# A change to a kernel

A Trainium2 kernel in raw Bass. Each change is traced through the code before it is run; then its result is given, and at the end why.

## The inputs

From the reference program:

~~~python
D_MODEL = 1024
BATCH = 1
SEQ = 256
DEPTH = 1
RET_HEADS = 4
RET_DK = 128
RET_DV = 256
RET_CHUNK = 128
ROPE_BASE = 10000.0
ATT_PATTERNS = ((128, 1), (512, 4), (2048, 16))
ATT_GROUPS = 3
ATT_HEADS_PER_GROUP = 4
ATT_HEADS = ATT_GROUPS * ATT_HEADS_PER_GROUP
ATT_DH = 128
ATT_QBLOCK = 128
REL_BUCKETS = 32
REL_MAX_EXACT = REL_BUCKETS // 2
REL_MAX_DIST = 2048
N_EXPERTS = 32
TOP_K = 4
D_EXPERT = D_MODEL
SWIGLU_LIMIT = 7.0
SWIGLU_ALPHA = 1.702
MOE_BLOCK = 128
EPS = 1e-6
GN_EPS = 1e-5
RET_QK_W = RET_HEADS * RET_DK
RET_V_W = RET_HEADS * RET_DV
ATT_W = ATT_HEADS * ATT_DH
ATT_OUT_W = ATT_HEADS_PER_GROUP * ATT_DH
IN_SPLITS = (RET_QK_W, RET_QK_W, RET_V_W, RET_V_W, ATT_W, ATT_W, ATT_W, D_MODEL, D_MODEL)
IN_W = 9728
DEPTH_2 = 2
N_MIXERS = 2
HEAD_DIM = 64
N_MIX_HEADS = 12
W_MIX = N_MIX_HEADS * HEAD_DIM
N_MEM_HEADS = 4
W_MEM = N_MEM_HEADS * HEAD_DIM
N_MEM = 256
GMLP_CHUNK = 128
MOBA_BLOCK = 256
MOBA_TOPK = 3
MOBA_Q_BLOCK = 64
LN_EPS = 1e-5
def setup_inputs(seed=0):
    out = dict(first_inputs(seed))
    for name, value in second_inputs(seed + 1).items():
        if name != "x":
            out[name + "_2"] = value
    return out
def setup_inputs(seed=0):
    import zlib
    import numpy as np
    out = dict(_drawn_inputs(seed))
    spreads = {}
    factors = {'g_mix': 4.208,
     'rel_bias': 5.609,
     'g_ffn': 3.565,
     'b_router': 5.51,
     'b_mlp1': 8.0,
     'b_mlp2': 45.157,
     'g_final': 2.715,
     'a_ln_v_g_2': 89.906,
     'a_ln_v_b_2': 91.574,
     'a_b_s_2': 8.948,
     'mem_2': 2.758,
     'w_mem_kv_2': 2.694}
    for name, (base, spread) in spreads.items():
        noise = np.random.default_rng([zlib.crc32(name.encode()), seed]).standard_normal(out[name].shape)
        drawn = base * np.exp(spread * noise) if base else spread * noise
        out[name] = __import__('jax').numpy.asarray(drawn.astype(out[name].dtype))
    for name, factor in factors.items():
        out[name] = (out[name] * factor).astype(out[name].dtype)
    return out
~~~

## The kernel

This version passes the check below. Parts that the changes do not touch are left out, as marked.

~~~python
import math
from contextlib import ExitStack
import numpy as np
import concourse.bass as bass
from concourse import mybir
FP32 = mybir.dt.float32
F32R = mybir.dt.float32r
I32 = mybir.dt.int32
ALU = mybir.AluOpType
ACT = mybir.ActivationFunctionType
AX = mybir.AxisListType
P = 128
S = 256
T = S // P
D = 1024
KC = D // P
N = 512
# ... lines 18 to 22 left out
E = 32
# ... lines 24 to 28 left out
HEADS, DH = 12, 64
# ... lines 30 to 36 left out
BANKS = 8
WIDE = 256
UNIT = SLOT // 2
BUFFERS = 4
# ... lines 41 to 69 left out
    half = RDK // 2
# ... lines 71 to 90 left out
class Job:
    def __init__(self, name, by, slots, units):
        self.name, self.by, self.slots, self.units = name, by, slots, units
        self.twin_before = None
        self.index = self.bank = self.freed = self.before = self.hi = None
        self.apart, self.ahead = False, 1
class Jobs:
    def __init__(self, banks):
        self.banks, self.turn = list(banks), 0
        self.list, self.by_name, self.counts, self.last_in = [], {}, {"act": 0, "dve": 0}, {}
        self.jobs = self.highs = self.parts = self.taken = 0
        self.slots, self.units, self.released, self.raw_released = [], [], {}, {}
# ... lines 103 to 113 left out
        for part in range(parts):
# ... lines 115 to 118 left out
    def rows(self, w, col, n=N):
        per = SLOT // n
        total = w.shape[0] // P
        return [self._slot("rows", w[P * k:P * min(k + per, total), col:col + n].rearrange("(k p) n -> p k n", p=P)) for k in range(0, total, per)]
# ... lines 123 to 126 left out
    def add(self, name, by, slots=(), bank=None, high=False, twin=False):
        job = Job(name, by, list(slots), [u for q in slots for u in self.slots[q][2]])
        job.index = self.jobs
        self.jobs += 1
        if bank is None:
            if twin:
                self.turn += self.turn % 2
            bank = self.banks[self.turn % len(self.banks)]
            self.turn += 2 if twin else 1
        job.bank, job.before = bank, self.last_in.get(bank)
# ... lines 137 to 141 left out
        job.freed = self.counts[by]
        if high:
            self.highs += 1
            job.hi = self.highs
        self.list.append(job)
        self.by_name[name] = job
        self._release(job)
        return job
    def pair(self, name, by, slots, apart=False, ahead=1):
        for t in range(T):
            job = self.add(f"{name}t{t}", by, slots)
            job.apart, job.ahead = apart, ahead
    def piece(self, name, by, slots):
        job = Job(name, by, list(slots), [])
# ... lines 156 to 162 left out
        job.freed = self.taken
# ... lines 164 to 178 left out
    def full(self, name):
        return self.by_name[name].index + 1
    def sequence(self):
        passed, later = 0, []
        head = [n for n, job in enumerate(self.list) if (job.name == self.opens if self.opens else 0 in job.units)][0]
# ... lines 184 to 187 left out
        raw = [n for n, job in enumerate(self.list[:head]) if job.slots]
# ... lines 189 to 191 left out
        for n, job in enumerate(self.list):
# ... lines 193 to 197 left out
            if n == head:
                for u in range(2, BUFFERS):
                    yield from split(u)
            before, after = job.units, []
            if job.apart:
                shared = len(job.units) - BUFFERS
                if job.name[-1] == "0":
                    before = job.units[:shared]
                else:
                    before, after = job.units[shared:shared + job.ahead], job.units[shared + job.ahead:]
            for u in (*later, *before) if job.units else before:
                if u == passed:
                    passed += 1
                    if u + BUFFERS < len(self.units):
                        yield from split(u + BUFFERS)
# ... lines 213 to 216 left out
class Stream:
    def __init__(self, nc, sem, jobs, ring, ring_slots, high, low, here=(), aside=()):
        self.aside, self.aside_here = list(aside), sem("aside_here") if aside else None
        self.nc, self.jobs, self.ring, self.ring_slots, self.high, self.low = nc, jobs, ring, ring_slots, high, low
        self.full, self.part, self.taken = sem("full"), sem("part_done"), sem("slot_taken")
# ... lines 222 to 224 left out
        self.hi_ready, self.lo_ready = sem("hi_ready"), sem("lo_ready")
# ... lines 226 to 228 left out
    def wait_freed(self, eng, name):
        job = self.jobs.by_name[name]
        eng.wait_ge(self.freed[job.by], job.freed)
# ... lines 232 to 246 left out
    def load(self, sp, q):
        kind, src, _ = self.jobs.slots[q]
        if self.aside_of(q) is None and q >= self.ring_slots:
# ... lines 250 to 253 left out
            else:
                sp.wait_ge(self.lo_ready, self.jobs.slots[old][2][-1] + 1)
        k, n = src.shape[1], src.shape[2]
        sp.dma_start(self.slot(q)[:, 0:k * n].rearrange("p (k n) -> p k n", n=n), src).then_inc(self.here_of(q)[0], 16)
    def views(self, u):
        q, part, chunks, n = self.jobs.units[u]
        if self.jobs.slots[q][0] == "wide":
            raw = self.slot(q).rearrange("p (k n) -> p k n", k=KC)[:, :, P * part:P * part + P]
            return raw, *(b[:, u % BUFFERS, :].rearrange("p (k n) -> p k n", k=KC) for b in (self.high, self.low))
        raw = self.slot(q)[:, UNIT * part:UNIT * part + chunks * n]
        return raw, self.high[:, u % BUFFERS, 0:chunks * n], self.low[:, u % BUFFERS, 0:chunks * n]
    def split_high(self, act, u):
        raw, hi, _ = self.views(u)
        self.wait_here(act, self.jobs.units[u][0])
        if u >= BUFFERS:
            self.wait_tensor(act, self.jobs.released[u - BUFFERS])
        self.nc.scalar.copy(hi, raw).then_inc(self.hi_ready, 1)
    def split_low(self, dve, u):
        raw, hi, lo = self.views(u)
        dve.wait_ge(self.hi_ready, u + 1)
        self.nc.vector.tensor_tensor(lo, raw, hi.bitcast(FP32), ALU.subtract).then_inc(self.lo_ready, 1)
    def start(self, pe, job):
        if job.before is not None:
            pe.wait_ge(self.freed[job.before.by], job.before.freed)
        if job.twin_before is not None:
            pe.wait_ge(self.freed[job.twin_before.by], job.twin_before.freed)
    def natural(self, pe, jobs, outs, xh, xl, ready=None, part=slice(None), opened=0, only=None, second_tile=None):
        units = jobs[0].units
        total = sum(self.jobs.units[u][2] for u in units)
        shared = len(units) - BUFFERS if jobs[0].apart else len(units)
# ... lines 284 to 288 left out
        for u, tiles, final in passes:
            _, _, chunks, n = self.jobs.units[u]
            pe.wait_ge(self.lo_ready, u + 1)
# ... lines 292 to 296 left out
            for c in range(chunks):
                if u == units[0] and only is not None and c == only:
                    return
                if u == units[0] and c < opened:
                    k += 1
                    continue
                hi, lo = (b[:, u % BUFFERS, n * c:n * c + n] for b in (self.high, self.low))
                for t in tiles:
                    s = slice(P * t, P * t + P)
                    self.nc.tensor.matmul(outs[t], xh[:, k, s], hi, start=k == 0, stop=False)
                    self.nc.tensor.matmul(outs[t], xh[:, k, s], lo, start=False, stop=False)
                    last = self.nc.tensor.matmul(outs[t], xl[:, k, s], hi, start=False, stop=k == total - 1)
# ... lines 309 to 313 left out
    def transposed(self, pe, job, bank, xh, xl, opened=0, only=None):
        for a, u in enumerate(job.units):
            pe.wait_ge(self.lo_ready, u + 1)
            for k in range(opened if a == 0 else 0, KC):
                if only is not None and k == only:
                    return
                out = bank[:, S * a:S * a + S]
                hi, lo = (b[:, u % BUFFERS, P * k:P * k + P] for b in (self.high, self.low))
                self.nc.tensor.matmul(out, hi, xh[:, k, :], start=k == 0, stop=False)
# ... lines 323 to 328 stand in the diff
            for k in range(KC):
                hi, lo = (b[:, u % BUFFERS, P * k:P * k + P] for b in (self.high, self.low))
                out = banks[:, N * a:N * a + N]
                if k:
                    self.nc.tensor.matmul(out[:, 0:S], lo, both[:, k, 0], start=False, stop=False)
                last = self.nc.tensor.matmul(out, hi, both[:, k].rearrange("p h s -> p (h s)"), start=k == 0, stop=k == KC - 1)
                if k == 0:
                    self.nc.tensor.matmul(out[:, 0:S], lo, both[:, k, 0], start=False, stop=False)
# ... lines 337 to 359 left out
def keep_busy(nc, M, bank, n):
    common = M["common"]
    for _ in range(n):
        nc.tensor.matmul(bank[:, 0:2 * P], common[:, 0:P], common[:, 0:2 * P], start=True, stop=True)
# ... lines 364 to 374 left out
def mixer(nc, M, A, scratch):
    x_sb, bank, small = M["x"], M["bank"], M["small"]
# ... lines 377 to 385 left out
    M = dict(M, mixer=ctx.enter_context(nc.sbuf_tensor("mixer_consts", [P, TABLE_W["mixer"]], FP32)))
    ring = ctx.enter_context(nc.sbuf_tensor("mixer_ring", [P, RING_MIX * SLOT], FP32))
    high = ctx.enter_context(nc.sbuf_tensor("mixer_w_hi", [P, BUFFERS, UNIT], F32R))
    low = ctx.enter_context(nc.sbuf_tensor("mixer_w_lo", [P, BUFFERS, UNIT], F32R))
# ... lines 390 to 428 left out
    jobs = Jobs(range(BANKS - 1))
# ... lines 430 to 446 left out
        for half in range(2):
# ... lines 448 to 453 left out
    def column(g, k):
        job = jobs.by_name["col1" if g else "col0a" if k < 4 else "col0b"]
        n = k if g else k % 4
        return job, bank[job.bank][:, n:n + 1]
    for name, col in (("rq", 0), ("rk", 512), ("rv0", 1024), ("rv1", 1536)):
        jobs.pair(name, "dve" if name in ("rq", "rk") else "act", jobs.rows(w_in, col))
# ... lines 460 to 463 left out
    for n in range(2):
        jobs.pair(f"rg{n}", "act", jobs.rows(w_in, 2048 + N * n))
        some_ada()
    units = [(h, t) for h in range(RH) for t in range(T)]
# ... lines 468 to 478 left out
    for g in range(AG - 1):
        jobs.pair(f"av{g}", "act", jobs.rows(w_in, 6144 + N * g))
        if g == 0:
            for n in range(4):
                jobs.add(f"retT{n}", "dve", high=True)
# ... lines 484 to 489 left out
    for u in range(len(units) + 1):
# ... lines 491 to 496 left out
        if filler and u < len(units):
            divided_at[len(jobs.units) + BUFFERS] = u
            for _ in range(2 if u == 1 else 1):
                name, by, w, col = filler.pop(0)
                jobs.pair(name, by, jobs.rows(w, col, WIDE if name[:2] == "gb" else N))
# ... lines 502 to 504 left out
        if u:
            jobs.add(f"ao{u - 1}", "dve", high=True)
        some_ada()
    assert not filler and not ada_left
    for half in range(2):
        jobs.pair(f"to{half}", "dve", jobs.rows(A["w_att_o"][0], N * half), apart=half == 1, ahead=2)
    for t in range(T):
        for half in range(2):
            jobs.add(f"mT{t}{half}", "dve", high=True)
# ... lines 514 to 518 left out
    for half in range(2):
        jobs.pair(f"wo{half}", "dve", jobs.rows(A["w_o"][0], N * half), apart=True, ahead=3)
    with ctx:
        def sem(name):
            return M["semaphore"]("mix_" + name)
        stream = Stream(nc, sem, jobs, [(ring, SLOT * n) for n in range(RING_MIX)], RING_MIX, high, low, aside=[(base, 0), (base, SLOT)])
        full, freed_by_act, freed_by_dve = stream.full, stream.freed["act"], stream.freed["dve"]
# ... lines 526 to 535 left out
        def high_places(job, b, parts=None):
# ... lines 537 to 544 left out
        def on_sync(sp):
# ... lines 546 to 555 left out
            sp.wait_ge(full, jobs.full("ao7"))
            for k in range(AHEAD):
                up_load(sp, M, A, 0, k)
        def on_gpsimd(pool):
# ... lines 560 to 569 left out
            pool.wait_ge(full, jobs.full("ao7"))
# ... lines 571 to 580 left out
        def on_scalar(act):
# ... lines 582 to 587 left out
            for what, job in jobs.sequence():
# ... lines 589 to 600 left out
                if job.by != "act":
                    if name in ("col0a", "col0b"):
                        act.wait_ge(freed_by_act, jobs.by_name["nT11"].freed)
# ... lines 604 to 673 left out
        def on_vector(dve):
# ... lines 675 to 688 left out
            def divide(u):
# ... lines 690 to 693 left out
                pr = probs[:, u % 2, :, 0:w]
                nc.vector.tensor_scalar(pr, pr, rsum[:, u % 2:u % 2 + 1], None, ALU.mult).then_inc(probs_ready, 1)
            def take(job):
# ... lines 697 to 699 left out
                for k in range(2):
                    rows, c = slab[:, D * k:D * k + D], cs[:, 2 * j + k:2 * j + k + 1]
# ... lines 702 to 720 left out
            for what, job in jobs.sequence():
# ... lines 722 to 734 left out
                if job.hi:
                    dve.wait_ge(full, job.index + 1)
                    dve.wait_ge(xh_ready, job.hi)
# ... lines 738 to 742 left out
                if job.by != "dve":
                    if name[:2] == "ga":
                        half, t = int(name[2]), int(name[4])
                        cols = slice(N * half, N * half + N)
                        wait_freed(dve, f"ro{half}t{t}")
                        wait_freed(dve, name)
                        nc.vector.scalar_tensor_tensor(m1[:, t, cols], sig[:, t, cols], 1.0, m1[:, t, cols], ALU.add, ALU.mult).then_inc(ga_applied, 1)
# ... lines 750 to 773 left out
                if name in ("col0a", "col0b"):
# ... lines 775 to 780 left out
                    for k in [*part, None]:
                        if k is not None:
                            nc.vector.tensor_scalar(hT[:, k, :], nT[:, k, :], scale[:, k:k + 1], shift[:, k:k + 1], ALU.mult, ALU.add).then_inc(h_value, 1)
                        low = part[-1] if k is None else k - 1
                        if low >= part[0]:
                            dve.wait_ge(h_value, low + 1)
                            dve.wait_ge(hx_high, low + 1)
                            nc.vector.tensor_tensor(xl[:, low, :], hT[:, low, :], xh[:, low, :].bitcast(FP32), ALU.subtract).then_inc(hx_low, 1)
# ... lines 789 to 804 left out
                if name[:2] in ("rq", "rk"):
# ... lines 806 to 815 left out
                    lo, hi = rot[:, t, i, :, 0:64], rot[:, t, i, :, 64:128]
# ... lines 817 to 823 left out
                    nc.vector.tensor_tensor(hi, hi, rtmp[:, 1], ALU.add).then_inc(rot_ready, 1)
# ... lines 825 to 855 left out
                cols = slice(N * half, N * half + N)
                dve.wait_ge(full, job.index + 1)
                if name.startswith("to"):
                    wait_freed(dve, f"gb{2 * half + 1}t{t}")
                    nc.vector.scalar_tensor_tensor(sig[:, t, cols], sig[:, t, cols], 1.0, b, ALU.add, ALU.mult).then_inc(freed_by_dve, 1)
                    dve.wait_ge(freed_by_dve, job.freed)
                    dve.wait_ge(ga_applied, 2 * T)
                    nc.vector.scalar_tensor_tensor(m1[:, t, cols], sig[:, t, cols], 0.5, m1[:, t, cols], ALU.mult, ALU.add).then_inc(merged_ready, 1)
                elif name.startswith("wo"):
# ... lines 865 to 869 left out
                    nc.vector.tensor_tensor(moved[:, t, :], b, rows_mod[:, 0, cols], ALU.mult).then_inc(freed_by_dve, 1)
                    dve.wait_ge(freed_by_dve, job.freed)
                    nc.vector.tensor_tensor(x_sb[:, t, cols], x_sb[:, t, cols], moved[:, t, :], ALU.add).then_inc(x_ready, 1)
# ... lines 873 to 875 left out
        def on_tensor(pe):
# ... lines 877 to 883 left out
            short = {"pT70": 1, "ao7": 1, "to0t0": 1}
            for job in jobs.list:
# ... lines 886 to 1019 left out
                else:
# ... lines 1021 to 1028 left out
                    elif name.startswith("to"):
                        wait_freed(pe, "ao7")
# ... lines 1031 to 1061 left out
def experts(nc, M, A, mixed):
    x_sb, psum, bank, small = M["x"], M["psum"], M["bank"], M["small"]
    ctx = ExitStack()
    ring = ctx.enter_context(nc.sbuf_tensor("expert_ring", [P, RING * SLOT - AHEAD * WIDE_SLOT], FP32))
    M = dict(M, expert_ring=ring)
    arena = ctx.enter_context(nc.sbuf_tensor("expert_arena", [P, 8928], FP32))
# ... lines 1068 to 1087 left out
    gates = free(arena, 8320, T, E)
# ... lines 1089 to 1094 left out
    ident, ones, before = const(M, "ident"), const(M, "ones"), const(M, "before")
    halves, rows32 = const(M, "halves"), const(M, "rows32")
    numbers = const(M, "slots", ROUNDS, P)
    U, BA, BT, BY, BG = psum[:, 4 * N:6 * N], 4, 5, 6, 7
    PAIRS = E // 2
    jobs = Jobs([n for n in range(BANKS - 1) if n != mixed["last_bank"]])
    for t in range(T):
        for half in range(2):
# ... lines 1103 to 1106 left out
    with ctx:
        def sem(name):
            return M["semaphore"]("moe_" + name)
        full, freed_by_act, freed_by_dve = sem("full"), sem("freed_by_act"), sem("freed_by_dve")
# ... lines 1111 to 1123 left out
        def wait_freed(eng, name):
            job = jobs.by_name[name]
            eng.wait_ge(freed[job.by], job.freed)
# ... lines 1127 to 1142 left out
        def on_sync(sp):
# ... lines 1144 to 1149 left out
            def down_load(i, e, k, odd, free_first):
# ... lines 1151 to 1156 left out
                if k == 0:
                    sp.dma_start(M["ahead"][:, :].rearrange("p (k n) -> p k n", k=4), src).then_inc(odd_here[0], 16)
# ... lines 1159 to 1167 left out
            def raw_free(n):
                sp.wait_ge(mixed["lo_ready"], max(mixed["raw_split"][0:n]))
# ... lines 1170 to 1218 left out
        def on_scalar(act):
# ... lines 1220 to 1222 left out
            for t in range(T):
# ... lines 1224 to 1227 left out
                for half in range(2 if t == 0 else 0):
                    act.wait_ge(full, jobs.full(f"hT{t}{half}"))
                    nc.scalar.copy(actT[:, 4 * half:4 * half + 4, P * t:P * t + P], bank[jobs.by_name[f"hT{t}{half}"].bank].rearrange("p (k s) -> p k s", k=4)).then_inc(freed_by_act, 1)
# ... lines 1231 to 1277 left out
        def on_vector(dve):
            step = Chain(dve, step_sem)
            for half in range(2):
                dve.wait_ge(full, jobs.full(f"hT1{half}"))
                nc.vector.tensor_copy(actT[:, 4 * half:4 * half + 4, P:2 * P], bank[jobs.by_name[f"hT1{half}"].bank].rearrange("p (k s) -> p k s", k=4)).then_inc(freed_by_dve, 1)
# ... lines 1283 to 1289 left out
            for t in range(T):
                dve.wait_ge(full, jobs.full(f"lg{t}"))
                dve.wait_ge(mixed["freed_by_dve"], mixed["brow"])
                nc.vector.scalar_tensor_tensor(logits[:, t, :], bank[jobs.by_name[f"lg{t}"].bank][:, 0:E], rstd[:, t:t + 1], M["rows_logit"], ALU.mult, ALU.add).then_inc(freed_by_dve, 1)
# ... lines 1294 to 1320 left out
            def gate(r, e):
                for t in range(T):
                    nc.vector.scalar_tensor_tensor(gated[:, t, :], numbers[:, bass.ds(r, 1), :].rearrange("p o s -> p (o s)"), place[:, t, bass.ds(e, 1)],
                                                   gates[:, t, bass.ds(e, 1)].to_broadcast([P, P]), ALU.is_equal, ALU.mult).then_inc(gated_ready, 1)
# ... lines 1325 to 1327 left out
            def activate(i):
                dve.wait_ge(up_used, (i + 1) * UP)
                both = U.rearrange("p (n two) -> p n two", two=2)
                nc.vector.tensor_scalar(glu, both[:, :, 0], LIMIT, None, ALU.min).then_inc(glu_ready, 1)
                nc.vector.tensor_scalar(lin, both[:, :, 1], LIMIT, -LIMIT, ALU.min, ALU.max).then_inc(lin_ready, 1)
# ... lines 1333 to 1393 left out
        def on_tensor(pe):
            def start(name):
                job = jobs.by_name[name]
                if job.before is not None:
                    pe.wait_ge(freed[job.before.by], job.before.freed)
                return bank[job.bank]
# ... lines 1400 to 1426 left out
            def open_sums(r):
                if isinstance(r, int):
                    for name in jobs.by_name:
# ... lines 1430 to 1434 left out
            def gather(pairs, part, first_of_all=False, busy=0):
                keep_busy(nc, M, bank[BG], busy)
# ... lines 1437 to 1467 left out
            def down(i, j, n, last_of_round=False):
                here = last_here if last_of_round else odd_here if j else down_here
                nc.tensor.matmul(bank[BY], own[:, j, :], b2, start=True, stop=False)
                for k in range(KC):
                    if k % 4 == 0:
                        rows = last_rows(M, k // 4) if last_of_round else down_rows(M, j, k // 4)
                        pe.wait_ge(here[k // 4], (n + 1) * (32 if j and k and not last_of_round else 16))
                    for h in range(2):
                        last = nc.tensor.matmul(bank[BY][CAP * h:CAP * h + CAP, :], aT[:, k % 4, CAP * (k // 4):CAP * (k // 4) + CAP], rows[k % 4][:, N * h:N * h + N], start=False, stop=k == KC - 1)
# ... lines 1477 to 1498 left out
            def first_up(r):
# ... lines 1500 to 1506 left out
                if not later:
                    keep_busy(nc, M, bank[BG], 5)
# ... lines 1509 to 1525 left out
            def last_expert(r):
# ... lines 1527 to 1534 left out
                keep_busy(nc, M, bank[BG], 2)
# ... lines 1536 to 1559 left out
def load_ahead(sp, M, i, n, src):
    dst = M["ahead"][:, SLOT * n:SLOT * n + SLOT].rearrange("p (k n) -> p k n", n=src.shape[2])
# ... lines 1562 to 1565 left out
def layer(nc, M, A, i, out=None, summed=None, above=None):
    x_sb, bank, small = M["x"], M["bank"], M["small"]
# ... lines 1568 to 1570 left out
    CAT, HID, MEM = KC, KC, 2 * KC
    X = 2 * KC if i else 0
    arena = M["shared"]
    high = ctx.enter_context(nc.sbuf_tensor(f"layer{i}_w_hi", [P, BUFFERS, UNIT], F32R))
    low = ctx.enter_context(nc.sbuf_tensor(f"layer{i}_w_lo", [P, BUFFERS, UNIT], F32R))
    both = ctx.enter_context(nc.sbuf_tensor(f"layer{i}_x_parts", [P, HID + FC2, 2, S], F32R))
    xh, xl = both[:, :, 0, :], both[:, :, 1, :]
    rows = free(M["base"], 0, 4, D)
# ... lines 1579 to 1587 left out
    sums = M["psum"][:, 0:T * D].rearrange("p (t d) -> p t d", t=T)
# ... lines 1589 to 1594 left out
    jobs = Jobs(range(BANKS))
    w_kv, w_in = A["w_mem_kv_2"], A["b_w_in_2" if i else "a_w_in_2"][0]
    units = [("mem", 0, t) for t in range(T)]
# ... lines 1598 to 1607 left out
    def transposes(name, half_first=False):
        for t, half in [(t, h) for h in range(2) for t in range(T)] if half_first else [(t, h) for t in range(T) for h in range(2)]:
            jobs.add(f"{name}{t}{half}", "dve", high=True)
    if i == 0:
        jobs.banks, jobs.first = list(range(BANKS // 2, BANKS)), 1
        transposes("xT", half_first=True)
        jobs.banks, jobs.turn = list(range(BANKS)), BANKS // 2
        jobs.pair("vn0", "act", jobs.rows(w_in, W_MIX))
        transposes("memT")
        jobs.pair("vn1", "act", jobs.rows(w_in, W_MIX + N, W_MIX - N))
# ... lines 1618 to 1621 left out
        jobs.pair("un0", "act", jobs.rows(w_in, 0))
        jobs.add("qm", "act", jobs.wide(w_in, 2 * W_MIX))
        jobs.pair("un1", "act", jobs.rows(w_in, N, W_MIX - N))
# ... lines 1625 to 1628 left out
        jobs.pair("vm0", "act", jobs.rows(w_kv[0], W_MEM, W_MEM))
        weights_over(0)
        for n in range(3):
            jobs.add(f"mixT{n}", "dve", high=True)
        jobs.add("ao0", "dve", high=True)
        weights_over(1)
        jobs.add("ao1", "dve", high=True)
    else:
        jobs.turn = above["turn"]
        for t, half in ((0, 0), (0, 1), (1, 0), (1, 1)):
            if (t, half) == (1, 1):
                jobs.add("v_0t0", "act")
            jobs.add(f"xT{t}{half}", "dve", high=True)
        jobs.add("v_0t1", "act")
        jobs.opens = "v_0t1"
        jobs.add("qm", "act", jobs.wide(w_in, 3 * W_MIX))
        fill = [(f"{what}{n}", at + WIDE * n) for n in range(3) for what, at in (("q_", 0), ("k_", W_MIX), ("v_", 2 * W_MIX)) if (what, n) != ("v_", 0)]
        def some():
            if fill:
                name, col = fill.pop(0)
                if name[0] == "v":
                    jobs.pair(name, "act", jobs.rows(w_in, col, WIDE))
                else:
                    jobs.add(name, "act", jobs.wide(w_in, col))
        for u in range(len(units) + 1):
# ... lines 1654 to 1656 left out
                scores(u)
            if u:
                jobs.add(f"ao{u - 1}", "dve", high=True)
            some()
            if u == len(units) - 3:
# ... lines 1662 to 1668 stand in the diff
        jobs.pair("vm1", "act", jobs.rows(w_kv[1], W_MEM, W_MEM))
    else:
        transposes("yT")
    w_ffn = A["w_ffn_in_2"][i]
    for n in range(F2 // WIDE):
        jobs.add(f"fg{n}", "dve", jobs.wide(w_ffn, WIDE * n), twin=True)
        jobs.add(f"fu{n}", "dve", jobs.wide(w_ffn, F2 + WIDE * n), twin=True)
    for half in range(2):
        jobs.pair(f"fo{half}", "dve", jobs.rows(A["w_ffn_out_2"][i], N * half), apart=half == 1)
    with ctx:
# ... lines 1679 to 1682 left out
        slots = [(M["ahead"], 0), (M["ahead"], SLOT), (M["shared"], 9728), (M["kept"], 0)]
        stream = Stream(nc, sem, jobs, slots, RING_LAYER, high, low, M["ahead_here"][i])
        full, freed_by_act, freed_by_dve, wait_freed = stream.full, stream.freed["act"], stream.freed["dve"], stream.wait_freed
# ... lines 1686 to 1693 left out
        def two_banks(job):
            return M["psum"][:, N * job.bank:N * job.bank + 2 * N].rearrange("p (a h s) -> p a h s", a=2, h=2)
# ... lines 1696 to 1707 left out
        def on_sync(sp):
# ... lines 1709 to 1711 left out
            else:
                sp.wait_ge(above["lo_ready"], above["units"])
            for q in range(stream.loaded, len(jobs.slots)):
                stream.load(sp, q)
            if out is None:
# ... lines 1717 to 1719 left out
                for n, src in enumerate(first_slots(A, i + 1)):
                    old = max(q for q in range(len(jobs.slots)) if q % RING_LAYER == n)
                    sp.wait_ge(stream.lo_ready, jobs.slots[old][2][-1] + 1)
                    load_ahead(sp, M, i + 1, n, src)
            else:
                for t in range(T):
                    for half in range(2):
                        cols = slice(N * half, N * half + N)
                        sp.wait_ge(x_ready, 2 * (T + t) + half + 1)
                        sp.dma_start(out[0, P * t:P * t + P, cols], x_sb[:, t, cols]).then_inc(out_done, 16)
                sp.wait_ge(out_done, 16 * 2 * T)
        def on_gpsimd(pool):
            if i == 0:
                pool.wait_ge(fin_ready, 1)
                for n, name in enumerate(("a_ln_v_g_2", "a_ln_v_b_2")):
# ... lines 1735 to 1741 left out
            for n, name in enumerate(("ln_mix_g_2", "ln_mix_b_2", "ln_ffn_g_2", "ln_ffn_b_2")):
                pool.dma_start(rows[:, n, :].unsqueeze(1), A[name][i:i + 1, :].partition_broadcast(P)).then_inc(rows_here, 16)
            pool.wait_ge(rows_here, 64)
        def rows_high(act, name):
            job = jobs.by_name[name]
            act.wait_ge(full, job.index + 1)
            dst, src = two_parts(job, bank[job.bank], xh)
            nc.scalar.copy(dst, src).then_inc(xh_ready, 1)
        def rows_low(dve, name):
            job = jobs.by_name[name]
            dve.wait_ge(full, job.index + 1)
            dve.wait_ge(xh_ready, job.hi)
            dst, src = two_parts(job, bank[job.bank], xl)
            nc.vector.tensor_tensor(dst, src, two_parts(job, bank[job.bank], xh)[0].bitcast(FP32), ALU.subtract).then_inc(freed_by_dve, 1)
        def raw_values(n):
            return first_values(M)[:, UNIT * n:UNIT * n + UNIT].rearrange("p (a h s) -> p a h s", a=2, h=2)
        def values_high(act):
            act.wait_ge(M["values_here"], 16)
            act.wait_ge(above["full"], above["taken_in"])
            for n in range(2):
                nc.scalar.copy(both[:, 2 * n:2 * n + 2], raw_values(n)).then_inc(values_hi, 1)
        def values_low(dve):
            for n in range(2):
                dve.wait_ge(values_hi, n + 1)
                nc.vector.tensor_tensor(both[:, 4 + 2 * n:6 + 2 * n], raw_values(n), both[:, 2 * n:2 * n + 2].bitcast(FP32), ALU.subtract).then_inc(values_lo, 1)
        if i:
            values_hi, values_lo = sem("values_hi"), sem("values_lo")
            M["aside"].update(rows_high=rows_high, rows_low=rows_low, values_high=values_high, values_low=values_low)
        def on_scalar(act):
# ... lines 1771 to 1783 left out
            if i == 0:
                act.wait_ge(summed["up_used"], E * UP)
                for u in range(BUFFERS):
                    stream.split_high(act, u)
            for what, job in jobs.sequence():
                if what == "split":
                    if job >= BUFFERS or i:
                        stream.split_high(act, job)
                    continue
                name, b = job.name, bank[job.bank]
                pair = b.rearrange("p (a s) -> p a s", a=2)
                if name == "km0":
# ... lines 1796 to 1802 stand in the diff
                        final_roots()
                        act.wait_ge(scale_ready, 1)
                    continue
                if name.startswith("fg"):
                    n = int(name[2:])
                    if n >= 2:
# ... lines 1809 to 1822 left out
                if name[:2] in ("sa", "sb"):
# ... lines 1824 to 1827 left out
                    for n in range(2):
# ... lines 1829 to 1831 left out
                        last = nc.scalar.activation(dst, pair[:, n, :] if kind == "mem" else dst, ACT.Exp, bias=negmax[:, u % 2, at:at + 1], scale=scale, accum_out=lsum[:, u % 2, at:at + 1])
                        if n == 1 and kind == "mem":
                            last.then_inc(freed_by_act, 1)
                        elif n == 1:
                            last.then_inc(exp_ready, 1)
                    continue
                if job.by != "act":
                    if i == 0 and name == "fo1t0":
                        M["aside"]["values_high"](act)
# ... lines 1841 to 1846 stand in the diff
                act.wait_ge(full, job.index + 1)
                if name[:2] in ("vn", "un"):
                    n, t = int(name[2]), int(name[4])
                    w = W_MIX - N if n else N
                    dst = v_nat if name[0] == "v" else u_nat
                    last = nc.scalar.activation(dst[:, t, N * n:N * n + w], b[:, 0:w], ACT.Gelu_apprx_tanh, scale=rstd[:, t:t + 1])
                elif name == "qm":
                    last = nc.scalar.mul(qmT, pair, DH ** -0.5)
                elif name.startswith("km"):
                    last = nc.scalar.copy(free(M["kv"], 1024 * int(name[2]), 2, N_MEM), pair)
                elif name.startswith("vm"):
                    last = nc.scalar.copy(free(M["kv"], 1024 * int(name[2]) + 512, 2, W_MEM)[:, int(name[4]), :], b[:, 0:W_MEM])
                elif name.startswith("q_"):
                    n = int(name[2])
                    last = nc.scalar.mul(qT[:, 2 * n:2 * n + 2, :], pair, DH ** -0.5)
                elif name.startswith("k_"):
                    n = int(name[2])
                    last = nc.scalar.copy(kT[:, 2 * n:2 * n + 2, :], pair)
# ... lines 1865 to 1871 left out
        def on_vector(dve):
            step = Chain(dve, step_sem)
            roots = [0]
            def gain(t, half):
                cols = slice(N * half, N * half + N)
                nc.vector.tensor_tensor(x_sb[:, t, cols], sums[:, t, cols], g_fin[:, cols], ALU.mult).then_inc(fin_ready, 1)
# ... lines 1878 to 1887 left out
            def norm(t, pieces, v, g, b, ready):
# ... lines 1889 to 1895 left out
                for half in range(2):
                    cols = slice(w * half, w * half + w)
                    nc.vector.scalar_tensor_tensor(v[:, cols], v[:, cols], root[:, t:t + 1], b[:, cols], ALU.mult, ALU.add).then_inc(ready, 1)
            def divide(u):
# ... lines 1900 to 1906 left out
                pr = probs[:, u % 2, :, 0:w]
                nc.vector.tensor_tensor(pr, pr, lsum[:, u % 2, :].unsqueeze(2).to_broadcast([P, 4, w]), ALU.mult).then_inc(probs_ready, 1)
# ... lines 1909 to 1914 left out
            def hidden_low(n):
                dve.wait_ge(hid_ready, n + 1)
                dve.wait_ge(hid_high, n + 1)
                places = (slice(None), slice(HID + 2 * n, HID + 2 * n + 2), slice(None))
# ... lines 1919 to 1921 left out
            for what, job in jobs.sequence():
                if what == "split":
                    if job == BUFFERS and i == 0:
# ... lines 1925 to 1928 left out
                pair = b.rearrange("p (a s) -> p a s", a=2)
                if name == "xT00" and i == 0:
# ... lines 1931 to 1933 left out
                        gain(part % T, part // T)
                if name == "km0":
                    step.sync()
                    dve.wait_ge(v_rows_here, 32)
                    for tile in range(T):
                        norm(tile, 2, v_nat[:, tile, :], v_rows[:, 0, :], v_rows[:, 1, :], v_ready)
# ... lines 1940 to 1946 stand in the diff
                        divide(int(name[2:]) + 1)
                    continue
                if name.startswith("vn"):
                    n, t = int(name[2]), int(name[4])
                    wait_freed(dve, name)
                    step.mark(nc.vector.bn_stats(stats[:, t, n, :], v_nat[:, t, N * n:min(N * n + N, W_MIX)]))
                    continue
                if name[:2] in ("sa", "sb"):
# ... lines 1955 to 1957 left out
                    src = pair
                    if kind == "self":
# ... lines 1960 to 1962 left out
                        nc.vector.tensor_tensor(src, pair[:, :, 0:w], mask, ALU.add).then_inc(freed_by_dve, 1)
# ... lines 1964 to 1987 left out
                elif name.startswith("sv"):
# ... lines 1989 to 1991 left out
                    for j in range(4):
                        g = 4 * n + j
                        cols = u_nat[:, :, DH * g:DH * g + DH]
                        last = nc.vector.scalar_tensor_tensor(cols, b.rearrange("p (g c d) -> p g c d", g=4, c=T)[:, j], bsT[:, g:g + 1], cols, ALU.add, ALU.mult)
# ... lines 1996 to 1998 left out
                elif name[:2] in ("pr", "fo"):
                    half, t = int(name[2]), int(name[4])
                    if name == "pr0t0" and i == 0:
                        dve.wait_ge(normal_ready, T)
                    cols = x_sb[:, t, N * half:N * half + N]
                    nc.vector.scalar_tensor_tensor(cols, cols, ALPHA, b, ALU.mult, ALU.add).then_inc(freed_by_dve, 1)
                    dve.wait_ge(freed_by_dve, job.freed)
                    step.mark(nc.vector.bn_stats(stats[:, t, half, :], cols))
# ... lines 2007 to 2012 stand in the diff
                        norm(t, 2, x_sb[:, t, :], rows[:, r, :], rows[:, r + 1, :], x_ready)
                elif name.startswith("fu"):
                    n = int(name[2:])
                    halves_of(job, hid[:, n % 2, :])
                    wait_freed(dve, name)
# ... lines 2018 to 2023 left out
        def on_tensor(pe):
            def pair_of(job, at, ready=None, part=slice(None), opened=0, only=None):
                other = jobs.by_name[job.name[:-1] + "1"]
                if not part.start and not opened:
                    stream.start(pe, other)
# ... lines 2029 to 2035 stand in the diff
            def open_next(job):
                following = [j for j in jobs.list[jobs.list.index(job):] if j.units]
                ahead = following[0]
                stream.start(pe, ahead)
                wait_freed(pe, "xT11")
                if ahead.name[0] == "v":
                    opened[ahead.name] = 2
                    pair_of(ahead, X, only=2)
                else:
                    opened[ahead.name] = 4
                    stream.transposed(pe, ahead, bank[ahead.bank], xh[:, X:X + KC, :], xl[:, X:X + KC, :], only=4)
# ... lines 2047 to 2051 left out
            def values_of(job, begin, end):
                t, b = int(job.name[4]), bank[job.bank]
                rows_of = slice(P * t, P * t + P)
                for k in range(begin, end):
# ... lines 2056 to 2058 left out
                    hi, lo = (both[:, at + k // 2, k % 2, :] for at in (0, 4))
                    nc.tensor.matmul(b[:, 0:WIDE], xh[:, X + k, rows_of], hi, start=k == 0, stop=False)
                    nc.tensor.matmul(b[:, 0:WIDE], xh[:, X + k, rows_of], lo, start=False, stop=False)
                    last = nc.tensor.matmul(b[:, 0:WIDE], xl[:, X + k, rows_of], hi, start=False, stop=k == KC - 1)
                return last
            for job in jobs.list:
                name, b = job.name, bank[job.bank]
                if i and name == "xT10":
                    values = jobs.by_name["v_0t0"]
                    first_into(values)
# ... lines 2069 to 2074 stand in the diff
                    open_next(job)
                if name == early:
                    first = jobs.by_name["pr0t0"]
                    stream.start(pe, first)
                    if i:
                        wait_freed(pe, f"ao{units.index(('self', 1, 1))}")
                    pair_of(first, CAT, None if i else joined, begun)
                if name == "pr0t0":
                    if i:
                        keep_busy(nc, M, bank[jobs.by_name["ao6"].bank], 1)
                        wait_freed(pe, f"ao{len(units) - 1}")
                    pair_of(job, CAT, None if i else joined, slice(begun.stop, None))
                    continue
                if name not in opened:
                    first_into(job)
                if name in short:
                    keep_busy(nc, M, b, short[name])
# ... lines 2092 to 2112 left out
                elif name[:3] == "v_0":
                    last = values_of(job, opened.get(name, 0), KC)
                elif name[:2] in ("vn", "un", "v_"):
                    wait_freed(pe, "xT11")
                    pair_of(job, X, opened=opened.get(name, 0))
                    continue
                elif name[:2] in ("q_", "k_", "qm"):
                    wait_freed(pe, "xT11")
                    stream.transposed(pe, job, b, xh[:, X:X + KC, :], xl[:, X:X + KC, :], opened.get(name, 0))
# ... lines 2122 to 2137 left out
                elif name[:2] in ("sa", "sb"):
# ... lines 2139 to 2142 left out
                    r = slice(DH * part, DH * part + DH)
# ... lines 2144 to 2170 left out
                        last = nc.tensor.matmul(b[:, T * DH * j:T * DH * (j + 1)], wsT[:, g, :], v_nat[:, :, DH * g:DH * g + DH], start=True, stop=True)
                elif name.startswith("mixT"):
                    n = int(name[4])
                    wait_freed(pe, f"sv{n}")
                    for a in range(2):
                        for t in range(T):
# ... lines 2177 to 2182 stand in the diff
                    pair_of(job, CAT)
                    continue
                elif name.startswith("fo"):
                    pair_of(job, HID, lambda n: pe.wait_ge(hid_low, n + 1))
                    continue
                last.then_inc(full, 1)
        return Stage(on_sync, on_gpsimd, on_scalar, on_vector, on_tensor, x_ready=x_ready, lo_ready=stream.lo_ready, units=len(jobs.units),
# ... lines 2190 to 2212 left out
def program(nc, A, out):
    scratch = nc.dram_tensor("bias_by_distance", (AG * AH, TAB), FP32, kind="Internal").ap()
    with ExitStack() as ctx:
        def sb(name, shape, dt=FP32):
            return ctx.enter_context(nc.sbuf_tensor(name, shape, dt))
        psum = ctx.enter_context(nc.psum_tensor("psum", [P, BANKS * N], FP32))
        M = {
            "psum": psum,
            "bank": [psum[:, N * n:N * n + N] for n in range(BANKS)],
# ... lines 2222 to 2229 left out
            "up_here": [ctx.enter_context(nc.semaphore(f"up_here{k}")) for k in range(UP)],
# ... lines 2231 to 2243 left out
        M["ahead"] = sb("slots_ahead", [P, 2 * SLOT])
# ... lines 2245 to 2256 left out
    arrays, A = {}, {}
# ... lines 2258 to 2261 left out
        A[name] = nc.dram_tensor(f"in_{name}_dram", a.shape, _mybir.dt.from_np(a.dtype), kind="ExternalInput").ap()
# ... lines 2263 to 2266 left out
~~~

## The check

Each version is built for the chip and then run in the instruction-level simulator with its race detector on. The run must end, and the outputs must be finite and agree with the reference within bounds. A version can fail by a data race, a semaphore race, a deadlock, NaN or inf, wrong values, a read of memory that it has not written, or a refusal by the build. The simulator fills memory that was never written with NaN and refuses most reads of bytes that still belong to an earlier tile.

## Change 1, to the kernel above

~~~diff
--- before.py
+++ after.py
@@ -323,6 +323,17 @@
                 self.nc.tensor.matmul(out, hi, xl[:, k, :], start=False, stop=False)
                 last = self.nc.tensor.matmul(out, lo, xh[:, k, :], start=False, stop=k == KC - 1)
             last.then_inc(self.full if u == job.units[-1] else self.part, 1)
+    def twin_tile(self, pe, job, banks, both, t):
+        cols = slice(P * t, P * t + P)
+        for a, u in enumerate(job.units):
+            pe.wait_ge(self.lo_ready, u + 1)
+            out = banks[:, N * a:N * a + N].rearrange("p (h s) -> p h s", h=2)
+            for k in range(KC):
+                hi, lo = (b[:, u % BUFFERS, P * k:P * k + P] for b in (self.high, self.low))
+                last = self.nc.tensor.matmul(out[:, :, cols], hi, both[:, k, :, cols], start=k == 0, stop=False)
+                last = self.nc.tensor.matmul(out[:, 0, cols], lo, both[:, k, 0, cols], start=False, stop=k == KC - 1)
+            if t == T - 1:
+                last.then_inc(self.full if u == job.units[-1] else self.part, 1)
     def twin(self, pe, job, banks, both):
         for a, u in enumerate(job.units):
             pe.wait_ge(self.lo_ready, u + 1)
@@ -1662,7 +1673,7 @@
                 some()
         assert not fill
     for half in range(2):
-        jobs.pair(f"pr{half}", "dve", jobs.rows(A["w_mix_out_2"][i], N * half), apart=half == 1, ahead=1 if i else 3)
+        jobs.pair(f"pr{half}", "dve", jobs.rows(A["w_mix_out_2"][i], N * half), apart=half == 1, ahead=2 if i else 3)
     if i == 0:
         jobs.add("km1", "act", jobs.wide(w_kv[1], 0))
         transposes("yT")
@@ -1796,7 +1807,7 @@
                     for tile in range(T):
                         take_root(tile)
                 if job.hi:
-                    if i and name[:3] == "xT0":
+                    if i and name[1:3] == "T0":
                         continue
                     rows_high(act, name)
                     if name == "xT11" and i == 0:
@@ -1841,6 +1852,9 @@
                     if i == 0 and name == "fo1t1":
                         for half in range(2):
                             M["aside"]["rows_high"](act, f"xT0{half}")
+                    if i and name == "pr1t1":
+                        for half in range(2):
+                            rows_high(act, f"yT0{half}")
                     if name.startswith("pr1t") or name.startswith("fo1t"):
                         take_root(int(name[4]))
                     continue
@@ -1940,7 +1954,7 @@
                 if name == "pr0t0":
                     dve.wait_ge(rows_here, 64)
                 if job.hi:
-                    if i and name[:3] == "xT0":
+                    if i and name[1:3] == "T0":
                         continue
                     rows_low(dve, name)
                     if name[:2] == "ao" and i and int(name[2:]) + 1 < len(units):
@@ -2007,6 +2021,9 @@
                     if name == "fo1t1" and i == 0:
                         for part in range(2):
                             M["aside"]["rows_low"](dve, f"xT0{part}")
+                    if name == "pr1t1" and i:
+                        for part in range(2):
+                            rows_low(dve, f"yT0{part}")
                     if half:
                         step.sync()
                         r = 0 if name[0] == "p" else 2
@@ -2029,7 +2046,7 @@
                 stream.natural(pe, (job, other), [bank[j.bank][:, 0:jobs.slots[j.slots[0]][1].shape[2]] for j in (job, other)], xh[:, at:, :], xl[:, at:, :], ready, part, opened, only)
             early = f"pT{len(units) - 1}:0" if i else "ao1"
             begun = slice(0, 2)
-            short = {"ao7": 1, "yT10": 5, "fg0": 3} if i else {"xT00": 1, "pT0:0": 2}
+            short = {"ao7": 1} if i else {"xT00": 1, "pT0:0": 2}
             def joined(n):
                 wait_freed(pe, "ao1" if n == 3 else f"mixT{n}")
             opened = {}
@@ -2069,6 +2086,13 @@
                     keep_busy(nc, M, bank[values.bank], 6)
                     opened["v_0t0"] = 5
                     values_of(values, 0, 5)
+                if i and name == "yT10":
+                    gates = jobs.by_name["fg0"]
+                    stream.start(pe, gates)
+                    keep_busy(nc, M, bank[gates.bank], 6)
+                    wait_freed(pe, "yT01")
+                    stream.twin_tile(pe, gates, M["psum"][:, N * gates.bank:N * gates.bank + 2 * N], both, 0)
+                    opened["fg0"] = 0
                 if job.units and name[-2:] == "t1":
                     continue
                 if i and name[:2] == "sa" and int(name[2:]) < len(units) - 1:
@@ -2177,6 +2201,9 @@
                             last = nc.tensor.transpose(b[:, S * a + P * t:S * a + P * t + P], u_nat[:, t, P * (2 * n + a):P * (2 * n + a) + P], ident)
                 elif name[:2] in ("fg", "fu"):
                     wait_freed(pe, "yT11")
+                    if i and name == "fg0":
+                        stream.twin_tile(pe, job, M["psum"][:, N * job.bank:N * job.bank + 2 * N], both, 1)
+                        continue
                     stream.twin(pe, job, M["psum"][:, N * job.bank:N * job.bank + 2 * N], both)
                     continue
                 elif name.startswith("pr"):
~~~

### Trace

1. The hunks in order:
 - New `Stream.twin_tile`: one 128-column tile of the gate product, in two PSUM banks, over `self.high`/`self.low` and `both`. It increments `part`/`full` only at `t == T - 1`.
 - `pr1` pair in layer 1: `ahead` 1 becomes 2, so split order moves.
 - on_scalar: in layer 1, high jobs with `name[1:3] == "T0"` are skipped. `yT00`, `yT01` go to the `pr1t1` turn, before `take_root(1)`.
 - on_vector: same skip, and `rows_low` for `yT0*` at `pr1t1`, before `norm(1)`.
 - `short` loses `yT10` and `fg0` in layer 1.
 - on_tensor: before `yT10`, start `fg0`, six filler matmuls, wait for `yT01`, tile 0 of `fg0`. At `fg0` itself only tile 1 runs.

2. Split order. `w_mix_out_2` has 1024 rows, which is 8 chunks. A slot of 2048 holds 4 chunks at n=512, so there are 2 slots and 4 units. With `BUFFERS = 4`, `shared = 0`. At `pr1t0`, `before = []`. At `pr1t1`, `before = units[0:2]`, and the other two go to `after`. Each passed unit yields `split(u + BUFFERS)`, so `fg0` units 0 and 1 are split at the `pr1t1` turn on both queues. Previously only unit 0 came that early. `twin_tile(…, 0)` waits `lo_ready` for both units, so this hunk is needed, and it suffices. The other two splits (those of `fu0`) come with a later job that has units.

3. Could those two splits block? `split_high` waits for `released[u - 4]`, the end of `pr1` units 0 and 1 on TensorE. TensorE runs both `pr1` tiles from the `pr1t0` turn and needs neither Act nor Vector's `pr1t1` turn for it, as the units of `pr1` are split already. The raw slot of `fg0` replaces the first `pr0` slot if the ring has the four listed entries; its split is long past. No block.

4. Cycle test at `pr1t1`. Act: splits, then `rows_high` for `yT00`, `yT01` (waits `full`), then `take_root(1)`. Vector: splits, the `pr1t1` update with its `freed_by_dve` increment, `bn_stats`, `rows_low` (waits `full` and `xh_ready`), then `step.sync()` and `norm(1)`. TensorE: `pr1`, transposes `yT00`, `yT01`, which read x tile 0. That tile is normalised by `norm(0)` in Vector's `pr1t0` turn, with `take_root(0)` in Act's. So tile 0 needs nothing from `norm(1)`. The `x_ready` count that `yT0*` waits for is left out; a per-tile count is what the job order and the `out` loop's `2 * (T + t) + half + 1` suggest. Act and Vector place the new pair in matching order, root after rows. No cycle in the printed lines.

5. Counts. `job.freed` and `job.hi` follow list order: `pr1t1`, `yT00`, `yT01`, `yT10`, `yT11`. Vector now frees `pr1t1` first, then `yT00`, `yT01`; later `yT10`. The increments come in list order, on one queue. The same holds for `xh_ready`: `yT0*` still precede `yT1*`. With `yT00` skipped at its own turn, it is not counted twice.

6. Does `name[1:3] == "T0"` catch more? Jobs in layer 1 include `pT0:0`, whose letters match. The test stands inside `if job.hi:`, so it matters only if pT jobs are high. `scores` is left out. Printed high jobs of layer 1 are `xT`, `ao`, `yT`; `xT0*` were skipped already. No printed line makes pT high, so this remains a small uncertainty.

7. Banks for `fg0`. Let `pr0t0` take turn p. Then `pr1t1` is p+3, `yT00`–`yT11` p+4 to p+7, and `fg0` p+8,p+9 or, after rounding to even, p+9,p+10. Modulo 8 its predecessors are `pr0t0`,`pr0t1` or `pr0t1`,`pr1t0`. All are freed by Vector before its `pr1t1` turn. `stream.start(pe, gates)` waits for `before` and `twin_before`, so the fillers and tile 0 do not meet a reader. `yT10` and `yT11` lie in other banks, so their Act and Vector reads do not collide with the open pair.

8. Operands of tile 0. `both[:, k, :, cols]` for k 0..7, columns 0..127, high and low. `wait_freed(pe, "yT01")` covers both `rows_low`, and each of those waited on `xh_ready`, so Act's writes are ordered too. The next writes of Act and Vector there are tile-1 columns for `yT1*`, whose transposes TensorE issues only behind tile 0. Region 0..7 earlier held the layer's first values, read by `v_0` jobs long before. Tile 1 waits for `yT11`.

9. PSUM bits. `out[:, :, cols]` addresses columns 0..127 and 256..383 of bank a in tile 0, and 128..255 and 384..511 in tile 1. At k=0 `start=True` clears the bank's written bits. As the Trainium skill's PSUM page has it, `first_mm` clears bits and not data over the whole bank, so tile 1's start would harm an open group. Tile 0 has all 8 chunks done by then, so its data stays. The fillers' bits in columns 0..255 are cleared by tile 0's start as well. After tile 0 nothing accumulates in its columns. Units a=0 and a=1 use separate banks. Each half gets hi·xh + lo·xh in h=0 and hi·xl in h=1, equal to `twin`.

10. Closing flags. The last hi matmul has `stop=False`, and only the lo matmul over h=0 carries `stop`. No matmul that carries `stop` addresses the h=1 columns, whereas `twin` ends with a full-width stop. Does a reader suffer? The Trainium skill's PSUM page says `last_mm` has no observable effect and that a synchronised read of an open sum is allowed. A builder or simulator check on group closure is not shown. It stays a residual risk, not a finding.

11. Releases. `twin_tile` at t=0 increments nothing; at t=1 unit 0 increments `part` and unit 1 `full`, as in `twin`. `fg1` splits over the same buffers wait for `part`/`full`, after both tiles' matmuls on an in-order matmul stream. `full` counts `yT10`, `yT11`, `fg0` in list order. `opened["fg0"] = 0` skips `first_into`, whose bank wait is replaced by the earlier `start`.

12. Shapes: moving `[128, 2, 128]` is 256 columns, the output is `[128, 2, 128]` within one bank, and both are float32r/fp32 starting at partition 0. They are legal by the 512-column rule.

13. Weighing: the riskiest new access is tile 0 of `fg0` reading `both` early, closed by `wait_freed(pe, "yT01")`, with `ahead=2` closing the weight side. Remaining doubts are the unstopped h=1 columns and the unseen `scores` and `x_ready` lines. The forecast is a pass.

Verdict before the run: it passes the check (chance of passing: 77 in 100).

### Result

The version passed the check.

## Why change 1 passed

A near version deadlocked:

~~~text
DeadlockException: Deadlock detected!
simulate(): machine quiescent with 39 timeline(s) still parked — deadlock:
  core 0 I-11365: parked on SemWait { wait: SyncWait { sync_type: semaphore, id: 237, ant_name: Some("layer1_lo_ready"), wait_mode: sem_ge_imm, wait_value: Some(28), wait_reg: None }, receive_overhead_ns: 29 }
  core 0
~~~

From that version to this one:

~~~diff
--- before.py
+++ after.py
@@ -1674,5 +1674,5 @@
         assert not fill
     for half in range(2):
-        jobs.pair(f"pr{half}", "dve", jobs.rows(A["w_mix_out_2"][i], N * half), apart=half == 1, ahead=1 if i else 3)
+        jobs.pair(f"pr{half}", "dve", jobs.rows(A["w_mix_out_2"][i], N * half), apart=half == 1, ahead=2 if i else 3)
     if i == 0:
         jobs.add("km1", "act", jobs.wide(w_kv[1], 0))
~~~

The place most easily broken is the early tile of `fg0`. TensorE now runs `twin_tile(…, 0)` before the transpose `yT10`, and its loop does `pe.wait_ge(self.lo_ready, u + 1)` for both units of the job.

Layer 1 has 18 units in `qm` and the eight `fill` jobs, two each. `pr0` and `pr1` hold units 18 to 25, so `fg0` is 26 and 27 and the second wait is for 28. That is the value in the near version's message, `layer1_lo_ready` at 28. The message prints no engine: it may be TensorE's wait in `twin_tile`, or SP's in `load`, which also waits for 28 before it reuses `fg0`'s slot. Either way unit 27 was never split.

`sequence` decides when unit 27 is split. For `pr1`, `shared` is 0 and `before` at `pr1t1` is `units[0:ahead]`. With `ahead=1` only unit 22 is passed, yielding split 26. Units 23 to 25 go to `after`; the line that hands them to `later` is left out, but the loop takes `later` up at the next job with units, which is `fg0`, behind `yT10` and `yT11`. Act and Vector then wait on `full` for `yT10`, which TensorE issues only after `twin_tile`: a cycle.

With `ahead=2`, split 27 also comes in the `pr1t1` turn. The rule is from the code, and the message bears it out. The kernel before the change ran `fg0` only at its own turn, so 1 was enough there.

On a chip. No chip run of this version is shown, and a pass in the simulator leaves that open.

The trace in hindsight. Step 2 decided it: it counted `shared = 0`, found both `fg0` units split at `pr1t1`, and said the `ahead` hunk "is needed, and it suffices". The near version's deadlock bears out the first half, and this version's pass the second. Step 3 rightly found that the earlier splits need from TensorE only the release of `pr1`'s first two units.

Steps 4, 6 and 10 left doubts open: the `x_ready` count for `yT0*`, whether `pT` jobs are high, and the h=1 columns without a stop. The run shows none of them fails in this check. Steps 4 and 6 rested on left-out lines, and step 3's slot reuse on an unprinted `RING_LAYER`.

To carry over. When a consumer is moved ahead of other jobs on one engine, check that every unit it waits for is produced, in the producers' own order, before the first job there that needs what the consumer's engine issues later.
